# A change to a kernel

A Trainium2 kernel in raw Bass. Each change is traced through the code before it is run; then its result is given, and at the end why.

## The inputs

From the reference program:

~~~python
D_MODEL = 1024
BATCH = 1
SEQ = 1024
DEPTH = 2
DEC_BATCH = 1
DEC_SEQ = 64
PAST_LEN = 256
CHUNK = 64
QBLOCK = 128
ROPE_THETA = 500000.0
EPS = 1e-6
HEAD_DIM = 64
ROT_DIM = HEAD_DIM // 4
A_HEADS = 8
A_KV_HEADS = 2
IDX_HEADS = 8
IDX_DIM = 32
IDX_ROT = IDX_DIM // 4
TOPK_MAX = 256
B_HEADS = 8
Q_RANK = 256
KV_RANK = 128
B_NOPE = 64
B_ROPE = 32
B_VDIM = 64
C_HEADS = 8
D_HEADS = 8
D_FF = 2816
CONV_W = 3
N_EVEN = (DEPTH + 1) // 2
N_ODD = DEPTH // 2
EVEN_SPLIT = [A_HEADS * HEAD_DIM, A_KV_HEADS * HEAD_DIM, A_KV_HEADS * HEAD_DIM,
              IDX_HEADS * IDX_DIM, IDX_DIM, IDX_HEADS, Q_RANK, KV_RANK, B_ROPE]
ODD_SPLIT = [C_HEADS * HEAD_DIM] * 3 + [C_HEADS] + [D_HEADS * HEAD_DIM] * 3
EVEN_IN = sum(EVEN_SPLIT)
ODD_IN = sum(ODD_SPLIT)
EVEN_MIX = A_HEADS * HEAD_DIM + B_HEADS * B_VDIM
ODD_MIX = (C_HEADS + D_HEADS) * HEAD_DIM
kernel_name = 'hybrid_dsa_mla_fox_stickbreak_convffn_step'
~~~

The reference program's inputs, by name, type and shape:

~~~text
x_prompt: float32 [1, 1024, 1024]
x_sample: float32 [1, 64, 1024]
cache_a_k: float32 [1, 1, 256, 2, 64]
cache_a_v: float32 [1, 1, 256, 2, 64]
cache_a_idx_k: float32 [1, 1, 256, 32]
cache_b_latent: float32 [1, 1, 256, 128]
cache_b_rope: float32 [1, 1, 256, 32]
cache_c_k: float32 [1, 1, 256, 8, 64]
cache_c_v: float32 [1, 1, 256, 8, 64]
cache_c_logf: float32 [1, 1, 256, 8]
cache_d_k: float32 [1, 1, 256, 8, 64]
cache_d_v: float32 [1, 1, 256, 8, 64]
state_ffn_conv: float32 [2, 1, 2, 2816]
g_mix: float32 [2, 1024]
g_ffn: float32 [2, 1024]
g_final: float32 [1024]
w_in_even: float32 [1, 1024, 1480]
g_b_q: float32 [1, 256]
g_b_kv: float32 [1, 128]
w_b_uq: float32 [1, 256, 768]
w_b_ukv: float32 [1, 128, 1024]
w_o_even: float32 [1, 1024, 1024]
w_in_odd: float32 [1, 1024, 3080]
b_forget: float32 [1, 8]
w_o_odd: float32 [1, 1024, 1024]
w_up: float32 [2, 1024, 5632]
w_conv: float32 [2, 3, 2816]
b_conv: float32 [2, 2816]
w_down: float32 [2, 2816, 1024]
~~~

## The kernel

This version passes the check below. Parts that the changes do not touch are left out, as marked.

~~~python
from contextlib import ExitStack
import concourse.bass as bass
from concourse import mybir
F32 = mybir.dt.float32
F32R = mybir.dt.float32r
BF16 = mybir.dt.bfloat16
ALU = mybir.AluOpType
ACT = mybir.ActivationFunctionType
AX_X = mybir.AxisListType.X
ds = bass.ds
P = 128
D = 1024
KD = D // P
SEQ, DEC, PAST = 1024, 64, 256
NT = SEQ // P
# ... lines 16 to 19 left out
EPS = 1e-6
HD = 64
A_IN, C_IN, D_IN = 1480, 1544, 1536
TOPK_P, TOPK_S = 256, 80
QR, KVR = 256, 128
FF = 2816
NF = FF // P
NEG = -1.0e30
GONE = -3.4e38
ROPE_COLS = 2 * (8 + 4 + 16)
RA, RI, RB = 0, 16, 24
FROM = 1
class Phase:
# ... lines 33 to 39 left out
    def sb(self, name, shape, dt=F32):
        return self.ctx.enter_context(self.nc.sbuf_tensor(f"{self.name}_{name}", shape, dt))
    def ps(self, name, shape=(P, 512), dt=F32):
        return self.ctx.enter_context(self.nc.psum_tensor(f"{self.name}_{name}", list(shape), dt))
    def sem(self, name):
        s = self.ctx.enter_context(self.nc.semaphore(f"{self.name}_{name}"))
        self.sems.append(s)
        return s
    def block(self):
        def reset(eng, share):
            for s in self.sems[share::4]:
                eng.sem_clear(s)
                eng.sem_inc(s, FROM)
        with self.nc.Block() as start:
            @start.sync
            def _(sp):
                reset(sp, 0)
            @start.tensor
            def _(pe):
                reset(pe, 1)
            @start.vector
            def _(dve):
                reset(dve, 2)
            @start.scalar
            def _(act):
                reset(act, 3)
# ... lines 66 to 74 left out
def key_tile(t):
    return (P * (t + 1), 0) if t < NT else (PAST + DEC, SEQ)
class Norm:
    def __init__(self, ph, nc, consts, x_loaded, x, g_dram, sbp=None):
        self.nc, self.x, self.x_loaded = nc, x, x_loaded
        self.ident = consts["ident"]
        self.g_dram = g_dram
        self.junk = ph.sb("junk", [P, D], BF16)
# ... lines 83 to 93 stand in the diff
        self.ht_ready = ph.sem("ht_ready")
        self.hf_ready = ph.sem("hf_ready")
        self.hi_ready = ph.sem("hi_ready")
        self.lo_ready = ph.sem("lo_ready")
    def load_g(self, sp):
        sp.dma_start(self.gT[:], self.g_dram.rearrange("(k p) -> p k", p=P),
                     allow_slow_non_contiguous=True).then_inc(self.g_in, 16)
# ... lines 101 to 119 stand in the diff
        for b in range(2):
            for k in range(4):
                last = self.nc.tensor.transpose(self.tp[b][:, k * P:(k + 1) * P],
                                                self.hn[:, (4 * b + k) * P:(4 * b + k + 1) * P], self.ident[:])
            last.then_inc(self.ht_ready, 1)
    def dve_scale_g(self, dve, i):
        dve.wait_ge(self.hi_ready, FROM + i * 2)
        dve.wait_ge(self.lo_ready, FROM + i * 2)
        if isinstance(i, int) and i == 0:
            dve.wait_ge(self.g_in, FROM + 16)
        for b in range(2):
            dve.wait_ge(self.ht_ready, FROM + i * 2 + b + 1)
            self.nc.vector.tensor_tensor(self.hf[:, 4 * b:4 * b + 4, :],
                                         self.tp[b][:].rearrange("p (k t) -> p k t", k=4),
                                         bc(self.gT[:, 4 * b:4 * b + 4], P), ALU.mult).then_inc(self.hf_ready, 1)
# ... lines 135 to 149 left out
def projection(nc, dram, consts, kind, x_src, g_dram, w_dram, dst, out):
    even, fox = kind == "even", kind == "c"
# ... lines 152 to 155 left out
    ident = consts["ident"]
    with Phase(nc, f"proj_{kind}") as ph:
        sb, sem = ph.sb, ph.sem
# ... lines 159 to 164 left out
        proj = sb("proj", [P, width])
        trig = sb("trig", [P, TILES, ROPE_COLS]) if even else None
        norm = Norm(ph, nc, consts, None, x[:], g_dram)
# ... lines 168 to 174 left out
        stored, cache_in, cache_tp, cache_cp = sem("stored"), sem("cache_in"), sem("cache_tp"), sem("cache_cp")
        post, dve_step, passed = sem("post"), sem("dve_step"), sem("passed")
        dve_rope, stage_step, rr_done = sem("dve_rope"), sem("stage_step"), sem("rr_done")
        if even:
            rot = sb("rot", [P, 4, 10 * 16])
            stage = sb("stage", [P, P + 96])
            gq = sb("gq", [P, QR])
            gkv = sb("gkv", [P, KVR])
            lat = sb("lat", [P, KVR])
            cqn = norm.hf[:, 4:6, :].rearrange("p k t -> p (k t)")
            cqT = sb("cqT", [P, 2, P])
# ... lines 186 to 193 stand in the diff
        rows4 = norm.hn[:].rearrange("p (b c n) -> p b c n", b=2, c=4)
        if even:
            ck, ci, cl, cr = rows4[:, :, 0], rows4[:, :, 1], rows4[:, :, 2], rows4[:, :, 3, 0:96]
        nstore = 5 if even else 2
        def keycol(i, tail):
            return OWN if tail else i * P
        def tiles(eng):
            with eng.Fori(0, NT) as i:
                yield i, False
            yield NT, True
        block = ph.block()
        @block.sync
        def _(sp):
# ... lines 207 to 211 left out
            if even:
                sp.dma_start(gq[:], dram["g_b_q"][0:1, :].to_broadcast([P, QR])).then_inc(gq_in, 16)
                sp.dma_start(gkv[:], dram["g_b_kv"][0:1, :].to_broadcast([P, KVR])).then_inc(gq_in, 16)
                sp.dma_start(wuq[:], dram["w_b_uq"][0].rearrange("(k p) n -> p k n", p=P)).then_inc(gq_in, 16)
                for b in range(2):
                    r = slice(b * P, (b + 1) * P)
                    sp.dma_start(ck[:, b], dram["cache_a_k"][0, 0, r].rearrange("t g d -> t (g d)")).then_inc(cache_in, 16)
                    sp.dma_start(dst["v"][:, NT + b, :], dram["cache_a_v"][0, 0, r].rearrange("t g d -> t (g d)")).then_inc(cache_in, 16)
# ... lines 220 to 238 left out
            def store(i, tail):
# ... lines 240 to 254 left out
                sp.sem_inc(passed, 1)
# ... lines 256 to 264 left out
            sp.wait_ge(stored, FROM + (NT + 1) * 16 * nstore)
            if even:
                sp.wait_ge(qbT_stored, FROM + (NT + 1) * 16)
        @block.scalar
        def _(act):
# ... lines 270 to 284 left out
                    c0 = SEQ + b * P
                    s.activation(dst["kT"][:, :, c0:c0 + P], mm[b][:].rearrange("p (c t) -> p c t", c=4),
                                 ACT.Copy).then_inc(cache_cp, 1)
            for i, tail in tiles(act):
# ... lines 289 to 295 stand in the diff
                act.wait_ge(tq_ready, FROM + (3 if even else 2) * i)
                for g in range(ng):
                    act.wait_ge(mm_ready, FROM + ng * i + g + 1)
                    s.activation(proj[:, go[g]:go[g] + gw[g]], mm[g][:, 0:gw[g]], ACT.Copy).then_inc(proj_act, 1)
                vt = KT - 1 if tail else i
                vs = slice(640, 768) if even else slice(1024, 1536)
# ... lines 302 to 311 stand in the diff
                    kk = ds(kc, n) if not tail else slice(kc, kc + n)
                    act.wait_ge(tq_ready, FROM + 3 * i + 1)
                    s.activation(dst["qaT"][:, :, q], tq[0][:].rearrange("p (c t) -> p c t", c=4)[:, :, 0:n], ACT.Copy,
                                 scale=HD ** -0.5).then_inc(tq_act, 1)
# ... lines 316 to 324 left out
                    for g in range(2):
# ... lines 326 to 328 left out
                        s.activation(qbT[:, 4 * g:4 * g + 4, :], tq[g][0:96, :].rearrange("p (h t) -> p h t", h=4),
                                     ACT.Copy, scale=96 ** -0.5).then_inc(qbT_ready, 1)
                else:
# ... lines 332 to 337 left out
                    s.activation(dst["qT"][:, :, q], tq[0][:].rearrange("p (c t) -> p c t", c=4)[:, :, 0:n], ACT.Copy,
                                 scale=HD ** -0.5).then_inc(tq_act, 1)
# ... lines 340 to 342 left out
        def rope(v, dve, i, src, tab, nh, hd, off, half, cnt):
# ... lines 344 to 348 left out
            v.tensor_tensor(r[0], x1, cos, ALU.mult).then_inc(dve_rope, 1)
            v.tensor_tensor(r[1], x2, sin, ALU.mult).then_inc(dve_rope, 1)
            v.tensor_tensor(r[2], x1, sin, ALU.mult).then_inc(dve_rope, 1)
            v.tensor_tensor(r[3], x2, cos, ALU.mult).then_inc(dve_rope, 1)
            dve.wait_ge(dve_rope, FROM + cnt + 4)
            v.tensor_tensor(x1, r[0], r[1], ALU.subtract).then_inc(dve_rope, 1)
            v.tensor_tensor(x2, r[2], r[3], ALU.add).then_inc(dve_rope, 1)
# ... lines 356 to 358 left out
        def _(dve):
# ... lines 360 to 369 left out
            dve.wait_ge(norm.g_in, FROM + 16)
            dve.wait_ge(cache_tp, FROM + 2)
            for i, tail in tiles(dve):
                norm.dve_norm(dve, i)
                norm.dve_scale_g(dve, i)
                dve.wait_ge(mm_ready, FROM + ng * i)
                norm.dve_lo(dve, i, [hhi[:, 0:4, :], hhi[:, 4:8, :]], [hlo[:, 0:4, :], hlo[:, 4:8, :]])
                dve.wait_ge(proj_act, FROM + ng * i + ng)
                if not even:
                    continue
                c = 24 * i
                dve.wait_ge(trig_in, FROM + 16)
# ... lines 382 to 395 stand in the diff
                              proj[:, 0:512].rearrange("p (g c d) -> p c g d", g=2, d=HD))
                v.tensor_copy(stage[:, P + 64:P + 96], proj[:, 1448:1480]).then_inc(post, 1)
                dve.wait_ge(tq_ready, FROM + 3 * i + 3)
                n = DEC if tail else P
                q = ds(i * P, n) if not tail else slice(SEQ, TOK)
                v.tensor_copy(cqT[:], tq[2][:, 2 * P:4 * P].rearrange("p (c t) -> p c t", c=2)).then_inc(cqT_ready, 1)
                v.tensor_scalar(dst["qiT"][:, :, q], tq[2][:, 0:2 * P].rearrange("p (c t) -> p c t", c=2)[:, :, 0:n],
                                32 ** -0.5, None, ALU.mult).then_inc(cqT_ready, 1)
                dve.wait_ge(qb_cp, FROM + 2 * i + 2)
                rope(v, dve, i, qb[:], RB, 8, 96, 64, 16, c)
        @block.tensor
        def _(pe):
            t = nc.tensor
            pe.wait_ge(cache_in, FROM + 16 * (16 if even else 4))
            if even:
                pe.wait_ge(stage_step, FROM + 2)
                for b in range(2):
                    t.transpose(mm[b][:, 0:P], ck[:, b], ident[:])
                    t.transpose(mm[b][:, P:2 * P], ci[:, b], ident[:])
                    t.transpose(mm[b][:, 2 * P:3 * P], cl[:, b, :], ident[:])
                    t.transpose(mm[b][0:96, 3 * P:4 * P], cr[:, b, :], ident[:]).then_inc(cache_tp, 1)
# ... lines 417 to 423 left out
            for i, tail in tiles(pe):
                norm.pe_transposes(pe, i)
                pe.wait_ge(norm.lo_ready, FROM + 2 * i + 2)
# ... lines 427 to 437 left out
                if even:
# ... lines 439 to 445 left out
                    t.transpose(tq[1][0:96, 3 * P:4 * P], stage[:, P:P + 96], ident[:]).then_inc(tq_ready, 1)
# ... lines 447 to 471 left out
TILES = NT + 1
UNITS = 2 * TILES
UNIT = [(t, h) for t in range(TILES) for h in range(2)]
def queries(t):
    return DEC if t == NT else P
# ... lines 477 to 485 left out
def attention(nc, dram, consts, kind, src, chunk0):
    ident, ident_bf = consts["ident"], consts["ident_bf"]
    stick, mla, fox, dsa = kind == "d", kind == "b", kind == "c", kind == "a"
    mask = None if dsa else consts[{"b": "mask_chunk", "c": "mask_causal", "d": "mask_strict"}[kind]]
    with Phase(nc, f"att_{kind}") as ph:
        sb, sem = ph.sb, ph.sem
# ... lines 492 to 513 left out
        staged, passed = sem("staged"), sem("passed")
# ... lines 515 to 525 left out
        block = ph.block()
        @block.sync
        def _(eng):
            with eng.Fori(0, 4) as p:
                if mla:
                    eng.wait_ge(pv_done, FROM + p * UNITS)
                    eng.dma_start(q[:], dram["qbT"][ds(2 * p, 2)].rearrange("h d t -> d h t")).then_inc(w_in, 16)
                    eng.dma_start(wkv[:], dram["w_b_ukv"][0, :, ds(p * 2 * P, 2 * P)]).then_inc(w_in, 16)
                for t in range(TILES):
                    s, n = t % 2, queries(t)
                    eng.wait_ge(o_out[s], FROM + o_count(p, t) + 1)
                    eng.dma_start(dram["att"][ds(p + chunk0, 1), :, t * P:t * P + n].rearrange("a p n -> (a p) n"),
                                  ot[s][:, 0:n]).then_inc(ot_stored[s], 16)
            for s in range(2):
                eng.wait_ge(ot_stored[s], FROM + 16 * 4 * len(O_USES[s]))
        @block.gpsimd
        def _(pool):
            g = nc.gpsimd
            if mla:
                g.tensor_copy(k[1][64:96, :], src["krT"][64:96, :]).then_inc(staged, 1)
                return
            with pool.Fori(0, 4) as p:
                pool.wait_ge(pv_done, FROM + p * UNITS)
                g.tensor_copy(q[:], one(src["qaT"] if dsa else src["qT"], p)).then_inc(staged, 1)
                if not dsa:
                    g.tensor_copy(k[:], one(src["kT"], p)).then_inc(staged, 1)
                    g.tensor_copy(v[:, 0:KT - 1], src["v"][:, 0:KT - 1, ds(p * P, P)]).then_inc(staged, 1)
                    g.tensor_copy(v[0:DEC, KT - 1], src["v"][0:DEC, KT - 1, ds(p * P, P)]).then_inc(staged, 1)
        staged_pair = (0 if mla else 1 if dsa else 4) + (2 if fox else 0)
        @block.tensor
        def _(pe):
# ... lines 557 to 647 left out
        def _(act):
            s_ = nc.scalar
            def soft(p, u):
# ... lines 651 to 653 left out
                if stick:
                    act.wait_ge(s_ready, FROM + m + 1)
                    act.wait_ge(sp_done, FROM + m)
                    s_.activation(ez[0:n, 0:w], S[s][0:n, 0:w], ACT.Abs).then_inc(abs_done, 1)
                    act.wait_ge(abs_done, FROM + m + 1)
                    s_.activation(ez[0:n, 0:w], ez[0:n, 0:w], ACT.Exp, scale=-1.0).then_inc(ez_done, 1)
                    act.wait_ge(ez_done, FROM + m + 1)
                    s_.activation(ez[0:n, 0:w], ez[0:n, 0:w], ACT.Ln, bias=1.0).then_inc(ln_done, 1)
                    act.wait_ge(arg_done, FROM + m + 1)
                    s_.activation(prob[s][0:n, 0:w], prob[s][0:n, 0:w], ACT.Exp).then_inc(prob_ready, 1)
                else:
                    act.wait_ge(max_done, FROM + m + 1)
                    s_.activation(prob[s][0:n, 0:w], S[s][0:n, 0:w], ACT.Exp, bias=nm[0:n, s:s + 1],
                                  accum_out=rs[0:n, s:s + 1]).then_inc(exp_done, 1)
            def output(p, u):
                t, h = UNIT[u]
                if h == 0:
                    return
# ... lines 672 to 677 stand in the diff
                        act.wait_ge(kv_ready, FROM + 9 * p + j + 1)
                        if j < 6:
                            c = slice((j % 3) * 448, (j % 3 + 1) * 448)
                            s_.activation(k[j // 3][0:HD, c], S[j % 2][0:HD, 0:448], ACT.Copy).then_inc(kv_out, 1)
                        else:
                            b0 = 4 * (j - 6)
                            b1 = min(b0 + 4, KT - 1)
                            last = s_.activation(v[:, b0:b1, :].rearrange("p b d -> p (b d)"),
# ... lines 686 to 697 left out
        def _(dve):
# ... lines 699 to 706 left out
            def finish(p, u):
# ... lines 708 to 710 left out
                if stick:
                    dve.wait_ge(ln_done, FROM + m + 1)
                    v_.scalar_tensor_tensor(sp[0:n, 0:w], S[s][0:n, 0:w], 0.0, ez[0:n, 0:w], ALU.max, ALU.add).then_inc(sp_done, 1)
                    dve.wait_ge(sp_done, FROM + m + 1)
                    v_.tensor_tensor_scan(prob[s][0:n, 0:w][:, ::-1], sp[0:n, 0:w][:, ::-1], sp[0:n, 0:w][:, ::-1],
                                          0.0, ALU.add, ALU.bypass).then_inc(scan_done, 1)
# ... lines 717 to 737 left out
def index_scores(nc, dram, consts, src):
    with Phase(nc, "index") as ph:
        sb, sem = ph.sb, ph.sem
        work = [sb(f"work{s}", [P, SEQ]) for s in range(2)]
        relu = [sb(f"relu{s}", [P, SEQ]) for s in range(2)]
        best = sb("best", [P, 8])
        S = [ph.ps(f"s{s}", (P, SEQ)) for s in range(2)]
        s_ready, relu_done, acc_done, step, passed = sem("s_ready"), sem("relu_done"), sem("acc_done"), sem("step"), sem("passed")
        block = ph.block()
        H = 8
        qiT, kiT, wi, bias, at = src["qiT"], src["kiT"], src["wi"], src["bias"], src["bias_at"]
        @block.tensor
        def _(pe):
            for t in range(TILES):
                w, k0 = key_tile(t)
                n = queries(t)
                for h in range(H):
                    u = t * H + h
                    if u >= 2:
                        pe.wait_ge(relu_done, FROM + u - 1)
                    hp = slice(32 * (h % 4), 32 * (h % 4) + 32)
                    for c0 in range(0, w, 512):
                        cw = min(512, w - c0)
                        last = nc.tensor.matmul(S[u % 2][0:n, c0:c0 + cw], qiT[hp, h // 4, t * P:t * P + n],
                                                kiT[hp, k0 + c0:k0 + c0 + cw], start=True, stop=True)
                    last.then_inc(s_ready, 1)
        @block.scalar
        def _(act):
            for t in range(TILES):
                w, n = key_tile(t)[0], queries(t)
                for h in range(H):
                    u = t * H + h
                    act.wait_ge(s_ready, FROM + u + 1)
# ... lines 771 to 813 stand in the diff
        sb, sem = ph.sb, ph.sem
        bf = sb("bf", [P, 8])
        u = sb("u", [P, KT, 8])
# ... lines 817 to 821 left out
        b_in, c_in, dstep, astep, tp_ready, tp_out, stored = (sem("b_in"), sem("c_in"), sem("dstep"), sem("astep"),
                                                              sem("tp_ready"), sem("tp_out"), sem("stored"))
        ident = consts["ident"]
        block = ph.block()
        @block.sync
        def _(sp):
            sp.dma_start(bf[:], dram["b_forget"][0:1, :].to_broadcast([P, 8])).then_inc(b_in, 16)
            sp.wait_ge(dstep, FROM + 8)
            for b in range(2):
                for c in (0, 32):
                    sp.dma_start(lf[:, NT + b, c:c + 8], dram["cache_c_logf"][0, 0, b * P:(b + 1) * P]).then_inc(c_in, 16)
            sp.dma_start(out["p_c_logf"].rearrange("(t p) h -> p t h", p=P), lf[:, 0:NT, 0:8]).then_inc(stored, 16)
            sp.dma_start(out["s_c_logf"], lf[0:DEC, KT - 1, 0:8]).then_inc(stored, 16)
            sp.wait_ge(stored, FROM + 32)
        @block.vector
        def _(dve):
# ... lines 838 to 842 left out
            v.tensor_tensor(u[:], fc[:], bf[:].unsqueeze(1).to_broadcast([P, KT, 8]), ALU.add).then_inc(dstep, 1)
# ... lines 844 to 847 left out
            v.tensor_copy(lf[:, 0:NT, 0:8], u[:, 0:NT]).then_inc(dstep, 1)
# ... lines 849 to 852 left out
            for c0, c1 in ((0, SEQ), (SEQ, KEYS)):
                for r in (slice(0, 8), slice(32, 40)):
                    a = lfT[r, c0:c1]
                    v.tensor_tensor_scan(cum[r, c0:c1], a, a, 0.0, ALU.add, ALU.bypass).then_inc(dstep, 1)
            dve.wait_ge(dstep, FROM + 12)
            v.tensor_scalar(dst["fk_all"][0:8, :], cum[0:8, :], -1.0, None, ALU.mult)
# ... lines 859 to 861 left out
            v.tensor_copy(dst["fq"][32:40, SEQ:TOK], cum[32:40, OWN:KEYS]).then_inc(dstep, 1)
            v.tensor_copy(dst["onehot"][:, :], ident[:, 0:8]).then_inc(dstep, 1)
            dve.wait_ge(dstep, FROM + 14)
            v.tensor_copy(dst["onehot"][32:40, :], ident[32:40, 32:40]).then_inc(dstep, 1)
# ... lines 866 to 871 stand in the diff
            s.activation(e[:], e[:], ACT.Exp, scale=-1.0).then_inc(astep, 1)
            act.wait_ge(astep, FROM + 2)
            s.activation(e[:], e[:], ACT.Ln, bias=1.0).then_inc(astep, 1)
            for b in range(3):
                act.wait_ge(tp_ready, FROM + b + 1)
                c0, c1 = b * 512, min(b * 512 + 512, KEYS)
                s.activation(lfT[:, c0:c1], tp[b][0:40, 0:c1 - c0], ACT.Copy).then_inc(tp_out, 1)
        @block.tensor
        def _(pe):
            pe.wait_ge(c_in, FROM + 64)
            for b in range(3):
                for i in range(4 * b, min(4 * b + 4, KT)):
                    r = DEC if i == KT - 1 else P
                    last = nc.tensor.transpose(tp[b][0:40, (i % 4) * P:(i % 4) * P + r], lf[0:r, i, :], ident[0:r, 0:r])
                last.then_inc(tp_ready, 1)
def output_projection(nc, dram, consts, layer, even, w_dram, x_src, xres, hT):
    with Phase(nc, f"out_{layer}") as ph:
        sb, sem = ph.sb, ph.sem
# ... lines 890 to 896 left out
        norm = Norm(ph, nc, consts, None, x[:], dram["g_ffn"][layer])
# ... lines 898 to 902 left out
        block = ph.block()
        def tiles(eng):
            with eng.Fori(0, NT) as i:
                yield i, False
            yield NT, True
        @block.sync
        def _(sp):
# ... lines 910 to 920 left out
            for i, tail in tiles(sp):
# ... lines 922 to 927 left out
                sp.wait_ge(norm.hn_ready, FROM + i)
# ... lines 929 to 934 left out
        def _(act):
            s = nc.scalar
            for k in range(KD):
                act.wait_ge(w_in[k % 2], FROM + 32 * (k // 2 + 1))
                s.activation(whi[:, k, :], wraw[:, k % 2, :], ACT.Copy).then_inc(w_hi, 1)
            for i, tail in tiles(act):
                n = DEC if tail else P
                act.wait_ge(a_in, FROM + 16 * i + 16)
# ... lines 943 to 950 stand in the diff
        def _(dve):
            v = nc.vector
            for k in range(KD):
                dve.wait_ge(w_hi, FROM + k + 1)
                v.tensor_tensor(wlo[:, k, :], wraw[:, k % 2, :], whi[:, k, :].bitcast(F32), ALU.subtract).then_inc(w_lo, 1)
            dve.wait_ge(norm.g_in, FROM + 16)
            for i, tail in tiles(dve):
                n = DEC if tail else P
                dve.wait_ge(a_hi, FROM + i + 1)
                dve.wait_ge(mm_ready, FROM + 2 * i)
                v.tensor_tensor(alo[:], a[:], ahi[:].bitcast(F32), ALU.subtract).then_inc(a_lo, 1)
                dve.wait_ge(x_in, FROM + 16 * i + 16)
                for g in range(2):
                    dve.wait_ge(mm_ready, FROM + 2 * i + g + 1)
                    v.tensor_tensor(x[:, g * 512:(g + 1) * 512], mm[g][:], x[:, g * 512:(g + 1) * 512], ALU.add).then_inc(added, 1)
                norm.dve_norm(dve, i)
                norm.dve_scale_g(dve, i)
                q = ds(i * P, n) if not tail else slice(SEQ, TOK)
                norm.dve_lo(dve, i, [hT[0][:, 0:4, q], hT[0][:, 4:8, q]], [hT[1][:, 0:4, q], hT[1][:, 4:8, q]], n)
        @block.tensor
        def _(pe):
            pe.wait_ge(w_lo, FROM + KD)
            for i, tail in tiles(pe):
                pe.wait_ge(a_lo, FROM + i + 1)
                pe.wait_ge(added, FROM + 2 * i)
                for g in range(2):
                    c = slice(g * 512, (g + 1) * 512)
                    for k in range(KD):
                        last = three_passes(nc, mm[g][:], (ahi[:, k, :], alo[:, k, :]), (whi[:, k, c], wlo[:, k, c]),
                                            k == 0, k == KD - 1)
                    last.then_inc(mm_ready, 1)
                norm.pe_transposes(pe, i)
# ... lines 983 to 987 left out
def conv_ffn(nc, dram, consts, layer, xres, hT, out, x_next):
    wup, wdn = dram["w_up"][layer], dram["w_down"][layer]
    last_layer = x_next is None
    with Phase(nc, f"ffn_{layer}") as ph:
        sb, sem = ph.sb, ph.sem
# ... lines 993 to 1005 left out
        st = sb("st", [P, 2 * NF])
        tail = sb("tail", [P, 4, NF])
# ... lines 1008 to 1018 left out
        block = ph.block()
# ... lines 1020 to 1027 left out
        def _(sp):
            for j in range(3):
                sp.dma_start(rowbuf[j * NF:(j + 1) * NF, 0:P],
                             dram["w_conv"][layer, j].rearrange("(c p) -> c p", p=P)).then_inc(tap_in, 16)
            sp.dma_start(rowbuf[3 * NF:4 * NF, 0:P], dram["b_conv"][layer].rearrange("(c p) -> c p", p=P)).then_inc(tap_in, 16)
            for j in range(2):
                sp.dma_start(rowbuf[j * NF:(j + 1) * NF, P:2 * P],
                             dram["state_ffn_conv"][layer, 0, j].rearrange("(c p) -> c p", p=P)).then_inc(tap_in, 16)
            with sp.Fori(0, NG) as i:
                for c in range(2):
                    f = (2 * i + c) * P
                    sp.wait_ge(u_lo, FROM + 2 * i + c)
                    for s in range(2):
                        sp.dma_start(uraw[:, s], wupv[:, s, :, ds(f, P)]).then_inc(uraw_in, 16)
                    if c == 0:
                        sp.wait_ge(d_lo, FROM + i)
                        sp.dma_start(draw[:], wdn[ds(f, 2 * P), :].rearrange("(c p) n -> p c n", p=P)).then_inc(draw_in, 16)
            sp.wait_ge(tail_out, FROM + 1)
            for g, name in ((0, "p_conv"), (1, "s_conv")):
                for j in range(2):
                    r0 = (2 * g + j) * NF
                    sp.dma_start(out[name][layer, j].rearrange("(c p) -> c p", p=P), rowbuf[r0:r0 + NF, 0:P]).then_inc(state_out, 16)
            sp.wait_ge(state_out, FROM + 64)
# ... lines 1051 to 1057 left out
        def _(act):
# ... lines 1059 to 1066 left out
            def chunk(i, c):
                for b in range(3):
# ... lines 1069 to 1080 left out
                    for g0, t0, w in gcols(b):
                        j = t0 - TB[b][0]
                        last = s.activation(cv[:, 0, j:j + w], G[:, g0 - 2:g0 - 2 + w], ACT.Identity,
                                            scale=ctap[:, c, 0:1], bias=ctap[:, c, 3:4])
# ... lines 1085 to 1104 left out
        def _(dve):
# ... lines 1106 to 1166 left out
        def _(pe):
            pe.wait_ge(tap_in, FROM + 96)
            for b, n in enumerate((4 * NF, 2 * NF)):
                nc.tensor.transpose(dn[b][:, 0:n], rowbuf[0:n, b * P:(b + 1) * P], consts["ident"][0:n, 0:n]).then_inc(tap_tp, 1)
# ... lines 1171 to 1195 left out
            nc.tensor.transpose(up[0][0:4 * NF, 0:P], tail[:].rearrange("p j c -> p (j c)"), consts["ident"][:]).then_inc(tail_tp, 1)
    if not last_layer:
        with Phase(nc, f"keep_{layer}") as ph:
            done = ph.sem("done")
            block = ph.block()
            @block.sync
            def _(sp):
# ... lines 1203 to 1215 stand in the diff
        def _(sp):
            sp.dma_start(g[:], dram["g_final"].unsqueeze(0).to_broadcast([P, D])).then_inc(g_in, 16)
            for t in range(TILES):
                sp.wait_ge(y_ready, FROM + t + 1)
                n = queries(t)
                dst = out["y_sample"] if t == NT else out["y_prompt"][t * P:(t + 1) * P]
                sp.dma_start(dst, y[0:n, t % 2, :]).then_inc(stored[t % 2], 16)
            sp.wait_ge(stored[0], FROM + 16 * ((TILES + 1) // 2))
            sp.wait_ge(stored[1], FROM + 16 * (TILES // 2))
        @block.scalar
        def _(act):
            for t in range(TILES):
# ... lines 1228 to 1252 stand in the diff
        def sb(name, shape, dt=F32):
# ... lines 1254 to 1260 stand in the diff
            block = ph.block()
            @block.sync
            def _(sp):
                sp.dma_start(ident[:], dram["patterns"][0]).then_inc(got, 16)
                for j in range(3):
                    sp.dma_start(raw[:, j, :], dram["patterns"][1 + j]).then_inc(got, 16)
            @block.vector
# ... lines 1268 to 1273 stand in the diff
        with ExitStack() as even:
            def esb(name, shape, dt=F32):
                return even.enter_context(nc.sbuf_tensor(name, shape, dt))
            widths = [key_tile(t)[0] for t in range(TILES)]
            src = {"qaT": esb("qaT", [P, 4, TOK]), "kaT": esb("kaT", [P, KEYS]), "v": esb("va", [P, KT, P]),
                   "qiT": esb("qiT", [P, 2, TOK]), "kiT": esb("kiT", [P, KEYS]), "wi": esb("wi", [P, TILES, 8]),
# ... lines 1280 to 1282 left out
            src["bias"] = esb("bias", [P, sum(widths)], BF16)
# ... lines 1284 to 1286 left out
        with ExitStack() as ff:
            xres = ff.enter_context(nc.sbuf_tensor("xres", [P, TILES, D], F32))
# ... lines 1289 to 1292 left out
        for kind, c0, w, chunk0 in (("c", 0, C_IN, 0), ("d", C_IN, D_IN, 4)):
            with ExitStack() as odd:
                def osb(name, shape, dt=F32):
                    return odd.enter_context(nc.sbuf_tensor(f"{kind}_{name}", shape, dt))
# ... lines 1297 to 1299 left out
                projection(nc, dram, consts, kind, x1, dram["g_mix"][1], dram["w_in_odd"][0][:, c0:c0 + w], src, out)
                if kind == "c":
                    src.update(fq=osb("fq", [P, TOK]), fk_all=osb("fk_all", [P, KEYS]), onehot=osb("onehot", [P, 8]))
                    forget(nc, dram, consts, src["fc"], src, out)
                attention(nc, dram, consts, kind, src, chunk0)
        with ExitStack() as ff:
            xres = ff.enter_context(nc.sbuf_tensor("xres_1", [P, TILES, D], F32))
# ... lines 1307 to 1313 stand in the diff
        "w_in_odd", "b_forget", "w_o_odd", "w_up", "w_conv", "b_conv", "w_down"]
_OUTS = [("y_prompt", (1, SEQ, D), (SEQ, D)), ("y_sample", (1, DEC, D), (DEC, D))] + [
    (f"{g}_{name}", (1, 1, n) + shape, (n, flat)) if name != "conv" else (f"{g}_conv", (2, 1, 2, FF), (2, 2, FF))
    for g, n in (("p", SEQ), ("s", DEC))
    for name, shape, flat in (("a_k", (2, 64), 128), ("a_v", (2, 64), 128), ("a_idx_k", (32,), 32),
                              ("b_latent", (KVR,), KVR), ("b_rope", (32,), 32), ("c_k", (8, 64), 512),
# ... lines 1320 to 1335 left out
def kernel(**inputs):
# ... lines 1337 to 1341 left out
    arrays, dram, out = {}, {}, {}
    for name, a in [(n, _np.ascontiguousarray(inputs[n])) for n in _INS] + list(_constants().items()):
        arrays[f"in_{name}_dram"] = a
        dram[name] = nc.dram_tensor(f"in_{name}_dram", a.shape, _mybir.dt.from_np(a.dtype), kind="ExternalInput").ap()
    for name, shape, flat in _OUTS:
        out[name] = nc.dram_tensor(f"out_{name}_dram", flat, F32, kind="ExternalOutput").ap()
    for name, shape in (("qbT", (8, 96, TOK)), ("att", (KD, P, TOK)), ("x1", (TOK, D))):
        dram[name] = nc.dram_tensor(f"scratch_{name}", shape, F32, kind="Internal").ap()
# ... lines 1350 to 1352 left out
~~~

## The check

Each version is built for the chip and then run in the instruction-level simulator with its race detector on. The run must end, and the outputs must be finite and agree with the reference within bounds. A version can fail by a data race, a semaphore race, a deadlock, NaN or inf, wrong values, a read of memory that it has not written, or a refusal by the build. The simulator fills memory that was never written with NaN and refuses most reads of bytes that still belong to an earlier tile.

## Change 1, to the kernel above

~~~diff
--- before.py
+++ after.py
@@ -83,11 +83,11 @@
         self.hn = ph.sb("hn", [P, D])
         self.hf = ph.sb("hf", [P, KD, P])
         self.gT = ph.sb("gT", [P, KD])
-        self.stat = ph.sb("stat", [P, 4])
+        self.eps = consts["eps"]
+        self.stat = ph.sb("stat", [P, 3])
         self.tp = [ph.ps("ht0"), ph.ps("ht1")]
         self.g_in = ph.sem("g_in")
         self.ssq = ph.sem("ssq")
-        self.ms = ph.sem("ms")
         self.rt = ph.sem("rt")
         self.rinv = ph.sem("rinv")
         self.hn_ready = ph.sem("hn_ready")
@@ -101,19 +101,18 @@
     def act_square(self, act, i, x_sem, x_val):
         act.wait_ge(x_sem, FROM + x_val)
         act.wait_ge(self.hn_ready, FROM + i)
-        self.nc.scalar.activation(self.junk[:], self.x, ACT.Square, accum_out=self.stat[:, 0:1]).then_inc(self.ssq, 1)
-    def act_sqrt(self, act, i):
-        act.wait_ge(self.ms, FROM + i + 1)
-        self.nc.scalar.activation(self.stat[:, 2:3], self.stat[:, 1:2], ACT.Sqrt).then_inc(self.rt, 1)
+        self.nc.scalar.activation(self.junk[:], self.x, ACT.Square, scale=D ** -0.5,
+                                  accum_out=self.stat[:, 0:1]).then_inc(self.ssq, 1)
+    def act_root(self, act, i):
+        act.wait_ge(self.ssq, FROM + i + 1)
+        self.nc.scalar.activation(self.stat[:, 1:2], self.stat[:, 0:1], ACT.Sqrt, bias=self.eps[:]).then_inc(self.rt, 1)
     def dve_norm(self, dve, i):
         v = self.nc.vector
-        dve.wait_ge(self.ssq, FROM + i + 1)
-        v.tensor_scalar(self.stat[:, 1:2], self.stat[:, 0:1], 1.0 / D, EPS, ALU.mult, ALU.add).then_inc(self.ms, 1)
         dve.wait_ge(self.rt, FROM + i + 1)
-        v.reciprocal(self.stat[:, 3:4], self.stat[:, 2:3]).then_inc(self.rinv, 1)
+        v.reciprocal(self.stat[:, 2:3], self.stat[:, 1:2]).then_inc(self.rinv, 1)
         dve.wait_ge(self.rinv, FROM + i + 1)
         dve.wait_ge(self.ht_ready, FROM + i * 2)
-        v.tensor_scalar(self.hn[:], self.x, self.stat[:, 3:4], None, ALU.mult).then_inc(self.hn_ready, 1)
+        v.tensor_scalar(self.hn[:], self.x, self.stat[:, 2:3], None, ALU.mult).then_inc(self.hn_ready, 1)
     def pe_transposes(self, pe, i):
         pe.wait_ge(self.hn_ready, FROM + i + 1)
         pe.wait_ge(self.hf_ready, FROM + i * 2)
@@ -186,8 +185,8 @@
             wuq = sb("wuq", [P, 2, 768])
             qb = sb("qb", [P, 8, 96])
             qbT = sb("qbT", [96, 8, P])
-            nst = sb("nst", [P, 8])
-            sq_done, ms_done, rt_done = sem("sq_done"), sem("ms_done"), sem("rt_done")
+            nst = sb("nst", [P, 6])
+            sq_done, rt_done = sem("sq_done"), sem("rt_done")
             cqT_ready, qb_mm, qb_cp, qbT_ready, gq_in, qbT_stored = (
                 sem("cqT_ready"), sem("qb_mm"), sem("qb_cp"), sem("qbT_ready"), sem("gq_in"),
                 sem("qbT_stored"))
@@ -289,7 +288,7 @@
                 n = DEC if tail else P
                 kc = keycol(i, tail)
                 norm.act_square(act, i, x_in, i * 16 + 16)
-                norm.act_sqrt(act, i)
+                norm.act_root(act, i)
                 act.wait_ge(mm_ready, FROM + ng * i)
                 norm.act_hi(act, i, [hhi[:, 0:4, :], hhi[:, 4:8, :]])
                 act.wait_ge(stored, FROM + i * 16 * nstore)
@@ -302,10 +301,12 @@
                 act.wait_ge(proj_act, FROM + ng * i + ng)
                 if even:
                     act.wait_ge(dve_step, FROM + i * 1)
-                    s.activation(norm.junk[:, 0:QR], proj[:, 1064:1320], ACT.Square, accum_out=nst[:, 0:1]).then_inc(sq_done, 1)
-                    s.activation(norm.junk[:, QR:QR + KVR], proj[:, 1320:1448], ACT.Square, accum_out=nst[:, 1:2]).then_inc(sq_done, 1)
-                    act.wait_ge(ms_done, FROM + i + 1)
-                    s.activation(nst[:, 4:6], nst[:, 2:4], ACT.Sqrt).then_inc(rt_done, 1)
+                    s.activation(norm.junk[:, 0:QR], proj[:, 1064:1320], ACT.Square, scale=QR ** -0.5,
+                                 accum_out=nst[:, 0:1]).then_inc(sq_done, 1)
+                    s.activation(norm.junk[:, QR:QR + KVR], proj[:, 1320:1448], ACT.Square, scale=KVR ** -0.5,
+                                 accum_out=nst[:, 1:2]).then_inc(sq_done, 1)
+                    act.wait_ge(sq_done, FROM + 2 * i + 2)
+                    s.activation(nst[:, 2:4], nst[:, 0:2], ACT.Sqrt, bias=norm.eps[:]).then_inc(rt_done, 1)
                     s.activation(one(dst["v"], vt), proj[:, vs], ACT.Copy)
                     s.activation(one(dst["wi"], i), proj[:, 1056:1064], ACT.Copy, scale=8 ** -0.5)
                     q = ds(i * P, n) if not tail else slice(SEQ, TOK)
@@ -382,14 +383,11 @@
                 c = rope(v, dve, i, proj[:, 0:640].rearrange("p (h d) -> p h d", d=64), RA, 10, 64, 0, 8, c)
                 c = rope(v, dve, i, proj[:, 768:1056].rearrange("p (h d) -> p h d", d=32), RI, 9, 32, 0, 4, c)
                 c = rope(v, dve, i, proj[:, 1448:1480].rearrange("p (h d) -> p h d", d=32), RB, 1, 32, 0, 16, c)
-                dve.wait_ge(sq_done, FROM + 2 * i + 2)
-                v.tensor_scalar(nst[:, 2:3], nst[:, 0:1], 1.0 / QR, EPS, ALU.mult, ALU.add)
-                v.tensor_scalar(nst[:, 3:4], nst[:, 1:2], 1.0 / KVR, EPS, ALU.mult, ALU.add).then_inc(ms_done, 1)
                 dve.wait_ge(rt_done, FROM + i + 1)
-                v.reciprocal(nst[:, 6:8], nst[:, 4:6]).then_inc(rr_done, 1)
+                v.reciprocal(nst[:, 4:6], nst[:, 2:4]).then_inc(rr_done, 1)
                 dve.wait_ge(rr_done, FROM + i + 1)
-                v.scalar_tensor_tensor(cqn, proj[:, 1064:1320], nst[:, 6:7], gq[:], ALU.mult, ALU.mult)
-                v.scalar_tensor_tensor(lat[:], proj[:, 1320:1448], nst[:, 7:8], gkv[:], ALU.mult, ALU.mult).then_inc(dve_step, 1)
+                v.scalar_tensor_tensor(cqn, proj[:, 1064:1320], nst[:, 4:5], gq[:], ALU.mult, ALU.mult)
+                v.scalar_tensor_tensor(lat[:], proj[:, 1320:1448], nst[:, 5:6], gkv[:], ALU.mult, ALU.mult).then_inc(dve_step, 1)
                 v.tensor_copy(stage[:, 0:P].rearrange("p (c d) -> p c d", c=4),
                               proj[:, 1024:1056].unsqueeze(1).to_broadcast([P, 4, 32]))
                 v.tensor_copy(norm.hf[:, 0:4, :].rearrange("p c (g d) -> p c g d", g=2),
@@ -672,6 +670,8 @@
                 act.wait_ge(pv_done, FROM + p * UNITS + u + 1)
                 act.wait_ge(ot_stored[t % 2], FROM + 16 * o_count(p, t))
                 s_.activation(ot[t % 2][:, 0:queries(t)], O[t % 2][:, 0:queries(t)], ACT.Copy).then_inc(o_out[t % 2], 1)
+            if stick:
+                s_.preload_act_table_set("natural_log_exp_and_others")
             with act.Fori(0, 4) as p:
                 if mla:
                     for j in range(9):
@@ -771,43 +771,55 @@
                     if u >= 2:
                         act.wait_ge(acc_done, FROM + u - 1)
                     nc.scalar.activation(relu[u % 2][0:n, 0:w], S[u % 2][0:n, 0:w], ACT.Relu).then_inc(relu_done, 1)
+        def wide(t):
+            return key_tile(t)[0] > (TOPK_P if t < NT else TOPK_S)
         @block.vector
         def _(dve):
             v = nc.vector
             steps = 0
+            def wk(t):
+                return work[t % 2][0:queries(t), 0:key_tile(t)[0]]
+            def weigh(t, h):
+                w, n, u = key_tile(t)[0], queries(t), t * H + h
+                dve.wait_ge(relu_done, FROM + u + 1)
+                r, f = relu[u % 2][0:n, 0:w], wi[0:n, t, h:h + 1]
+                if h == 0:
+                    v.tensor_scalar(wk(t), r, f, None, ALU.mult).then_inc(acc_done, 1)
+                else:
+                    dve.wait_ge(acc_done, FROM + u)
+                    v.scalar_tensor_tensor(wk(t), r, f, wk(t), ALU.mult, ALU.add).then_inc(acc_done, 1)
             v.memset(bias[DEC:P, at[NT]:at[NT] + key_tile(NT)[0]], 0.0)
+            for h in range(H):
+                weigh(0, h)
             for t in range(TILES):
                 w, n = key_tile(t)[0], queries(t)
-                wk = work[t % 2][0:n, 0:w]
-                for h in range(H):
-                    u = t * H + h
-                    dve.wait_ge(relu_done, FROM + u + 1)
-                    if h == 0:
-                        v.tensor_scalar(wk, relu[u % 2][0:n, 0:w], wi[0:n, t, h:h + 1], None, ALU.mult).then_inc(acc_done, 1)
-                    else:
-                        dve.wait_ge(acc_done, FROM + u)
-                        v.scalar_tensor_tensor(wk, relu[u % 2][0:n, 0:w], wi[0:n, t, h:h + 1], wk, ALU.mult, ALU.add).then_inc(acc_done, 1)
                 dve.wait_ge(acc_done, FROM + (t + 1) * H)
                 b = bias[0:n, at[t]:at[t] + w]
                 if t < NT:
                     v.memset(work[t % 2][0:P // 2, w - P // 2:w], -3.0e38).then_inc(step, 1)
                     steps += 1
                     dve.wait_ge(step, FROM + steps)
-                topk = TOPK_P if t < NT else TOPK_S
-                if w <= topk:
-                    v.tensor_scalar(b, wk, -2.9e38, NEG, ALU.is_lt, ALU.mult).then_inc(step, 1)
+                if not wide(t):
+                    v.tensor_scalar(b, wk(t), -2.9e38, NEG, ALU.is_lt, ALU.mult).then_inc(step, 1)
                     steps += 1
+                    for h in range(H):
+                        weigh(t + 1, h)
                     continue
-                with dve.Fori(0, topk // 8) as j:
-                    dve.wait_ge(step, FROM + steps + 2 * j)
-                    dve.sem_inc(passed, 1)
-                    v.max(best[0:n, :], wk).then_inc(step, 1)
-                    dve.wait_ge(step, FROM + steps + 2 * j + 1)
-                    dve.sem_inc(passed, 1)
-                    v.match_replace(wk, best[0:n, :], wk, GONE).then_inc(step, 1)
-                steps += 2 * (topk // 8)
+                rounds = (TOPK_P if t < NT else TOPK_S) // 8
+                part = [rounds * h // H for h in range(H + 1)]
+                for h in range(H):
+                    with dve.Fori(part[h], part[h + 1]) as j:
+                        dve.wait_ge(step, FROM + steps + 2 * j)
+                        dve.sem_inc(passed, 1)
+                        v.max(best[0:n, :], wk(t)).then_inc(step, 1)
+                        dve.wait_ge(step, FROM + steps + 2 * j + 1)
+                        dve.sem_inc(passed, 1)
+                        v.match_replace(wk(t), best[0:n, :], wk(t), GONE).then_inc(step, 1)
+                    if t < NT:
+                        weigh(t + 1, h)
+                steps += 2 * rounds
                 dve.wait_ge(step, FROM + steps)
-                v.tensor_scalar(b, wk, -3.2e38, NEG, ALU.is_gt, ALU.mult).then_inc(step, 1)
+                v.tensor_scalar(b, wk(t), -3.2e38, NEG, ALU.is_gt, ALU.mult).then_inc(step, 1)
                 steps += 1
 def forget(nc, dram, consts, fc, dst, out):
     with Phase(nc, "forget") as ph:
@@ -866,6 +878,7 @@
         @block.scalar
         def _(act):
             s = nc.scalar
+            s.preload_act_table_set("natural_log_exp_and_others")
             act.wait_ge(dstep, FROM + 4)
             s.activation(e[:], u[:], ACT.Abs).then_inc(astep, 1)
             act.wait_ge(astep, FROM + 1)
@@ -943,8 +956,8 @@
                 act.wait_ge(mm_ready, FROM + 2 * i)
                 s.activation(ahi[:], a[:], ACT.Copy).then_inc(a_hi, 1)
                 norm.act_square(act, i, added, 2 * i + 2)
+                norm.act_root(act, i)
                 s.activation(one(xres, i), x[:], ACT.Copy).then_inc(kept, 1)
-                norm.act_sqrt(act, i)
                 q = ds(i * P, n) if not tail else slice(SEQ, TOK)
                 norm.act_hi(act, i, [hT[0][:, 0:4, q], hT[0][:, 4:8, q]], n)
         @block.vector
@@ -1203,13 +1216,13 @@
                 sp.dma_start(x_next[0].rearrange("(t p) n -> p t n", p=P), xres[:, 0:NT, :]).then_inc(done, 16)
                 sp.dma_start(x_next[1], xres[0:DEC, NT, :]).then_inc(done, 16)
                 sp.wait_ge(done, FROM + 32)
-def final_norm(nc, dram, xres, out):
+def final_norm(nc, dram, consts, xres, out):
     with Phase(nc, "final") as ph:
         sb, sem = ph.sb, ph.sem
         g = sb("g", [P, D])
         junk = sb("junk", [P, D])
         y = sb("y", [P, 2, D])
-        st = sb("st", [P, 4, TILES])
+        st = sb("st", [P, 3, TILES])
         g_in, sq, step, rt, y_ready, stored = sem("g_in"), sem("sq"), sem("step"), sem("rt"), sem("y_ready"), [sem("stored0"), sem("stored1")]
         block = ph.block()
         @block.sync
@@ -1228,25 +1241,24 @@
                 n = queries(t)
                 if t:
                     act.wait_ge(sq, FROM + t)
-                nc.scalar.activation(junk[0:n, :], xres[0:n, t, :], ACT.Square, accum_out=st[0:n, 0, t:t + 1]).then_inc(sq, 1)
-            act.wait_ge(step, FROM + 2)
-            nc.scalar.activation(st[:, 2, :], st[:, 1, :], ACT.Sqrt).then_inc(rt, 1)
+                nc.scalar.activation(junk[0:n, :], xres[0:n, t, :], ACT.Square, scale=D ** -0.5,
+                                     accum_out=st[0:n, 0, t:t + 1]).then_inc(sq, 1)
+            act.wait_ge(step, FROM + 1)
+            act.wait_ge(sq, FROM + TILES)
+            nc.scalar.activation(st[:, 1, :], st[:, 0, :], ACT.Sqrt, bias=consts["eps"][:]).then_inc(rt, 1)
         @block.vector
         def _(dve):
             v = nc.vector
             v.memset(st[DEC:P, 0, NT:NT + 1], 1.0).then_inc(step, 1)
-            dve.wait_ge(step, FROM + 1)
-            dve.wait_ge(sq, FROM + TILES)
-            v.tensor_scalar(st[:, 1, :], st[:, 0, :], 1.0 / D, EPS, ALU.mult, ALU.add).then_inc(step, 1)
             dve.wait_ge(rt, FROM + 1)
-            v.reciprocal(st[:, 3, :], st[:, 2, :]).then_inc(step, 1)
-            dve.wait_ge(step, FROM + 3)
+            v.reciprocal(st[:, 2, :], st[:, 1, :]).then_inc(step, 1)
+            dve.wait_ge(step, FROM + 2)
             dve.wait_ge(g_in, FROM + 16)
             for t in range(TILES):
                 n = queries(t)
                 if t >= 2:
                     dve.wait_ge(stored[t % 2], FROM + 16 * (t // 2))
-                v.scalar_tensor_tensor(y[0:n, t % 2, :], xres[0:n, t, :], st[0:n, 3, t:t + 1], g[0:n, :], ALU.mult,
+                v.scalar_tensor_tensor(y[0:n, t % 2, :], xres[0:n, t, :], st[0:n, 2, t:t + 1], g[0:n, :], ALU.mult,
                                        ALU.mult).then_inc(y_ready, 1)
 def hybrid_step(nc, dram, out):
     with ExitStack() as ctx:
@@ -1254,7 +1266,8 @@
             return ctx.enter_context(nc.sbuf_tensor(name, shape, dt))
         ident, ident_bf = sb("ident", [P, P]), sb("ident_bf", [P, P], BF16)
         masks = {n: sb(n, [P, P], BF16) for n in ("mask_chunk", "mask_causal", "mask_strict")}
-        consts = {"ident": ident, "ident_bf": ident_bf, **masks}
+        eps = sb("eps", [P, 1])
+        consts = {"ident": ident, "ident_bf": ident_bf, "eps": eps, **masks}
         with Phase(nc, "start") as ph:
             raw = ph.sb("raw", [P, 3, P])
             got, done = ph.sem("got"), ph.sem("done")
@@ -1268,6 +1281,7 @@
             def _(dve):
                 dve.wait_ge(got, FROM + 64)
                 nc.vector.tensor_copy(ident_bf[:], ident[:])
+                nc.vector.memset(eps[:], EPS)
                 for j, m in enumerate(("mask_chunk", "mask_causal", "mask_strict")):
                     nc.vector.tensor_scalar(masks[m][:], raw[:, j, :], NEG, None, ALU.mult)
         x0 = (dram["x_prompt"][0], dram["x_sample"][0])
@@ -1307,7 +1321,7 @@
             hT = [ff.enter_context(nc.sbuf_tensor(f"hT{j}_1", [P, KD, TOK], F32R)) for j in range(2)]
             output_projection(nc, dram, consts, 1, False, dram["w_o_odd"][0], x1, xres, hT)
             conv_ffn(nc, dram, consts, 1, xres, hT, out, None)
-            final_norm(nc, dram, xres, out)
+            final_norm(nc, dram, consts, xres, out)
 _INS = ["x_prompt", "x_sample", "cache_a_k", "cache_a_v", "cache_a_idx_k", "cache_b_latent", "cache_b_rope",
         "cache_c_k", "cache_c_v", "cache_c_logf", "cache_d_k", "cache_d_v", "state_ffn_conv",
         "g_mix", "g_ffn", "g_final", "w_in_even", "g_b_q", "g_b_kv", "w_b_uq", "w_b_ukv", "w_o_even",
~~~

### Trace

1. The hunks in order.
 - `Norm`: `stat` shrinks from four columns to three, `self.eps` is taken from `consts`, and semaphore `ms` is gone.
 - `act_square` gains `scale=D ** -0.5`. `act_root` replaces `act_sqrt`, takes `bias=self.eps[:]` and waits on `ssq`. `dve_norm` loses its `ssq` wait and the mean op.
 - `projection`: `nst` goes from 8 columns to 6, `ms_done` is removed, and ACT waits on `sq_done` itself.
 - `attention` and `forget`: an activation table preload.
 - `index_scores`: the weighing of tile t+1 is interleaved with the rounds of tile t, touching `work`, `relu`, `acc_done` and `step`.
 - `output_projection`: `act_root` now precedes the `xres` copy.
 - `final_norm`: `st` has three planes and the `step` counts are renumbered.
 - `hybrid_step`: `eps` [128,1] is allocated and set in the start phase.

2. Who writes `eps` before its first read? `nc.vector.memset(eps[:], EPS)` runs in the block of `start`, with no increment of its own. Its first reader is the `projection` of a later Phase. `ident_bf` and the masks are written in that same block and also carry no increment, so all of them depend on the end of the block. The code that ends a Phase is left out. The memset sits before the three mask ops on the same engine, and the VectorEngine's queue is in order, so whatever covers the last mask covers `eps`. The tensor is entered in `ctx`, outside every Phase, so no later tile takes its bytes. As a bias operand it is a [128,1] fp32 SBUF column; the Trainium skill's ScalarE page gives bias as an immediate or a per-partition pointer, so it is legal.

3. Norm values. Square of `x * D**-0.5` accumulates to sum(x²)/D, and Sqrt adds `eps` before the root. The old code made sum/D + EPS first, which is the same quantity. The output columns are 0 (sum), 1 (root) and 2 (reciprocal), and `hn` reads `stat[:, 2:3]`. The three columns match all of the readers.

4. Norm ordering, trip i=0. ACT writes column 0 with `then_inc(self.ssq, 1)`, then `act.wait_ge(self.ssq, FROM + 1)`, so the same-engine read has a semaphore. The root bumps `rt` and DVE waits for `rt` at FROM+1. Does DVE still know that `x` is loaded without `ssq`? `rt` follows the `ssq` wait, which follows `act.wait_ge(x_sem, ...)`, so the chain holds. At i=1, may column 0 or 1 be overwritten early? `act.wait_ge(self.hn_ready, FROM + 1)` needs the first `hn`, which came after `rinv`, hence after the reciprocal had read column 1. Column 2 is rewritten only after `rt` of i=1, again behind that `hn_ready`. The tail i=8 uses the same counts with a constant 8.

5. `projection`, even kind. ACT makes two squares, each incrementing `sq_done`; at i=0 it waits for FROM+2, at i=4 for FROM+10, at i=8 for FROM+18. Two increments per trip match. The root fills `nst[:, 2:4]`, the reciprocal `nst[:, 4:6]`, and the two products use 4:5 and 5:6. The scales are 1/16 for QR=256 and 128**-0.5 for KVR. Reuse: `act.wait_ge(dve_step, FROM + i * 1)` requires the previous `lat`, issued after `rr_done`, so the old sums, roots and reciprocals are finished with. The removed `sq_done` wait on DVE is implied by `rt_done`. `junk` is rewritten by the next `act_square` after the `sq_done` wait. No hole appears here.

6. Preloads. The functions in the stick branch are Abs, Exp, Ln and Copy, and `forget` uses the same. The ScalarE page names `natural_log_exp_and_others` as holding exp and ln and says cheap functions are in every set. The method itself is not shown in the printed code and the Trainium skill does not describe it; no printed line contradicts it. It touches no tensor or semaphore of the kernel.

7. `index_scores`, widths. Tile 0 has w=128 and tile 1 has w=256, so `wide` is false for both (256 > 256 fails). Tiles 2 to 7 are wide, and tile 8 has w = 256+64 = 320 > 80, wide. Every tile must be weighed once: tile 0 before the loop, tiles 1 and 2 by the narrow branch, tiles 3 to 8 by the wide branch under `if t < NT`. Tile 8 weighs nothing further. The order of u is 0 to 71, consecutive, as ACT and PE count.

8. Rounds. For 32 rounds, `part` is 0,4,...,32. For 10 rounds it is 0,1,2,3,5,6,7,8,10. All ten are covered with no empty loop. Within a tile `steps` stays fixed and the wait is `FROM + steps + 2 * j` with j absolute, so at h=1, j=4 it needs eight increments, exactly those of four rounds. `weigh` increments only `acc_done`, so `step` is not disturbed. After the last part `steps += 2 * rounds` matches the old total.

9. Could `weigh(t+1, 0)` overwrite `work[(t+1)%2]` while tile t-1's last mask op still reads it? Steps by hand: tile 0 memset 1, mask 2; tile 1 memset 3 with `dve.wait_ge(step, FROM + steps)` at FROM+3. That covers the mask of tile 0 before `weigh(2, 0)` writes `work[0]`. Tile 7 likewise waits for its memset, after tile 6's mask, before `weigh(8, 0)` takes `work[0]`. Each later weigh waits `acc_done` FROM+u, its predecessor. The memset of tile t waits for `acc_done` at FROM+(t+1)*8.

10. `relu` and deadlock. ACT at u waits for `acc_done` FROM+u-1, that is unit u-2, which frees `relu[u%2]`. DVE at u waits for `relu_done` FROM+u+1; PE needs only `relu_done` FROM+u-1. At the first wide tile, t=2, ACT may run units 24 and 25 ahead and then stall until `weigh(3, 0)` arrives after four rounds; those rounds depend on nothing from ACT. No cycle forms.

11. `output_projection`. The `xres` copy now follows the root, so `hn_ready` no longer comes after it. Does the next load into `x` wait for the copy? The copy still bumps `kept`, but the waits of the sync loop are partly left out, so its consumer is not printed. The printed lines give no load that skips it.

12. `final_norm`. The memset makes `step` 1, ACT waits for FROM+1 and `sq` at FROM+9, then roots all of plane 0, with partitions 64 to 127 of column 8 at 1.0. The reciprocal makes `step` 2 and DVE waits for FROM+2. Planes 0, 1, 2 fit `[P, 3, TILES]`, and the call passes `consts`.

13. Space: `eps` adds 4 bytes per partition and the shrunken statistics give some back, so growth is small.

14. Weighing: no fault follows from a printed line. The riskiest new access is the early write of `work[(t+1)%2]`, closed by `dve.wait_ge(step, FROM + steps)` after the memset. What remains open is the unseen consumer of `kept` and the preload call. The forecast is a pass.

Verdict before the run: it passes the check (chance of passing: 86 in 100).

### Result

The version passed the check.

## Why change 1 passed

A near version was refused by the build:

~~~text
AssertionError: tensor_scalar on nc.gpsimd: op0=add and op1=pow must each be one of bypass, add, subtract, mult, max, min, is_equal, is_gt, is_ge, is_le, is_lt, the Pool engine's TENSOR_SCALAR op set (neuron-cc: NCC_IXCG966 "Instruction engine check failed (Pool)"; a bit-vector op pair is a Vector-engine-only form there, NCC_IBIR766). not_equal and the bit-vector ops run on nc.vector.tensor_scalar; divide, pow, mod and abs_max on neither engine's tensor_scalar
  line 1297, in hybrid_step: projection(nc, dram, consts, "even", x0, dram["g_mix"][0], dram["w_in_even"][0], src, out)
  line 396, in projection: @block.gpsimd
  line 399, in _: norm.pool_root(pool, i)
[cut]
~~~

From that version to this one (the hunks that bear on the fault; 12 others are left out):

~~~diff
--- before.py
+++ after.py
@@ -102,13 +104,14 @@
         self.nc.scalar.activation(self.junk[:], self.x, ACT.Square, scale=D ** -0.5,
                                   accum_out=self.stat[:, 0:1]).then_inc(self.ssq, 1)
-    def pool_root(self, pool, i):
-        pool.wait_ge(self.ssq, FROM + i + 1)
-        pool.wait_ge(self.hn_ready, FROM + i)
-        self.nc.gpsimd.tensor_scalar(self.stat[:, 1:2], self.stat[:, 0:1], EPS, -0.5, ALU.add, ALU.pow).then_inc(self.rinv, 1)
+    def act_root(self, act, i):
+        act.wait_ge(self.ssq, FROM + i + 1)
+        self.nc.scalar.activation(self.stat[:, 1:2], self.stat[:, 0:1], ACT.Sqrt, bias=self.eps[:]).then_inc(self.rt, 1)
     def dve_norm(self, dve, i):
         v = self.nc.vector
+        dve.wait_ge(self.rt, FROM + i + 1)
+        v.reciprocal(self.stat[:, 2:3], self.stat[:, 1:2]).then_inc(self.rinv, 1)
         dve.wait_ge(self.rinv, FROM + i + 1)
         dve.wait_ge(self.ht_ready, FROM + i * 2)
-        v.tensor_scalar(self.hn[:], self.x, self.stat[:, 1:2], None, ALU.mult).then_inc(self.hn_ready, 1)
+        v.tensor_scalar(self.hn[:], self.x, self.stat[:, 2:3], None, ALU.mult).then_inc(self.hn_ready, 1)
     def pe_transposes(self, pe, i):
         pe.wait_ge(self.hn_ready, FROM + i + 1)
@@ -394,12 +402,4 @@
                 dve.wait_ge(qb_cp, FROM + 2 * i + 2)
                 rope(v, dve, i, qb[:], RB, 8, 96, 64, 16, c)
-        @block.gpsimd
-        def _(pool):
-            for i, tail in tiles(pool):
-                norm.pool_root(pool, i)
-                if even:
-                    pool.wait_ge(sq_done, FROM + 2 * i + 2)
-                    pool.wait_ge(dve_step, FROM + i)
-                    nc.gpsimd.tensor_scalar(nst[:, 2:4], nst[:, 0:2], EPS, -0.5, ALU.add, ALU.pow).then_inc(rr_done, 1)
         @block.tensor
         def _(pe):
@@ -980,8 +981,4 @@
                 q = ds(i * P, n) if not tail else slice(SEQ, TOK)
                 norm.dve_lo(dve, i, [hT[0][:, 0:4, q], hT[0][:, 4:8, q]], [hT[1][:, 0:4, q], hT[1][:, 4:8, q]], n)
-        @block.gpsimd
-        def _(pool):
-            for i, tail in tiles(pool):
-                norm.pool_root(pool, i)
         @block.tensor
         def _(pe):
@@ -1247,13 +1244,13 @@
                 nc.scalar.activation(junk[0:n, :], xres[0:n, t, :], ACT.Square, scale=D ** -0.5,
                                      accum_out=st[0:n, 0, t:t + 1]).then_inc(sq, 1)
-        @block.gpsimd
-        def _(pool):
-            pool.wait_ge(step, FROM + 1)
-            pool.wait_ge(sq, FROM + TILES)
-            nc.gpsimd.tensor_scalar(st[:, 1, :], st[:, 0, :], EPS, -0.5, ALU.add, ALU.pow).then_inc(step, 1)
+            act.wait_ge(step, FROM + 1)
+            act.wait_ge(sq, FROM + TILES)
+            nc.scalar.activation(st[:, 1, :], st[:, 0, :], ACT.Sqrt, bias=consts["eps"][:]).then_inc(rt, 1)
         @block.vector
         def _(dve):
             v = nc.vector
             v.memset(st[DEC:P, 0, NT:NT + 1], 1.0).then_inc(step, 1)
+            dve.wait_ge(rt, FROM + 1)
+            v.reciprocal(st[:, 2, :], st[:, 1, :]).then_inc(step, 1)
             dve.wait_ge(step, FROM + 2)
             dve.wait_ge(g_in, FROM + 16)
~~~

The rule deciding the near version comes from the message. On `nc.gpsimd`, `tensor_scalar` takes only a listed op set, and `pow` is outside it; the message adds that `pow` runs on neither engine's `tensor_scalar`. The near version's `pool_root` used `EPS, -0.5, ALU.add, ALU.pow`, and the build stopped there, called from `projection`. Two further such lines, for `nst` and `st`, were not reached.

This version splits the inverse root into legal instructions. ACT runs `ACT.Sqrt, bias=self.eps[:]`, and the VectorEngine runs `v.reciprocal(self.stat[:, 2:3], self.stat[:, 1:2])`. The ScalarE page allows a per-partition bias operand, and in place of `Rsqrt` it names the same two operations in the other order, the VectorE reciprocal and then a `Sqrt` ACTIVATE.

With the mean op gone, ACT reads its own accumulator output, so the easiest break is a missing wait. `act.wait_ge(self.ssq, FROM + i + 1)` closes it, and `act.wait_ge(sq_done, FROM + 2 * i + 2)` does so for `nst`. Reuse of `stat` at the next trip is closed by `act.wait_ge(self.hn_ready, FROM + i)`, and reuse of `nst` by `act.wait_ge(dve_step, FROM + i * 1)`.

In `index_scores`, weighing tile t+1 early into the other `work` buffer is guarded by `dve.wait_ge(step, FROM + steps)` after the memset. That wait covers the previous tile's mask op. How the chip behaves is not run.

The trace in hindsight. The forecast was right. Steps 4 and 5 decided it, with step 9 for the interleaved weighing. Recounted: `sq_done` waits are FROM+2, FROM+10 and FROM+18 at i = 0, 4, 8; `part` for 10 rounds is 0,1,2,3,5,6,7,8,10. Step 2 rested on the unprinted end of a Phase, step 6 on an undescribed preload method, and step 11 on the unprinted consumer of `kept`. The pass settles these three for the simulator only.

To carry over. When a root or power moves to another engine, check that its op is in that engine's allowed set. When an intermediate op is removed, check that the engine now reading its own accumulator output waits on that output's semaphore.
